# A change to a kernel

A Trainium2 kernel in raw Bass. Each change is traced through the code before it is run; then its result is given, and at the end why.

## The inputs

From the reference program:

~~~python
D_MODEL = 2048
BATCH = 1
SEQ = 128
DEPTH = 1
DEC_BATCH = 1
DEC_SEQ = 512
PAST_LEN = 128
GRID_W = 64
MIX_WIDTH = D_MODEL
GLA_WIDTH = MIX_WIDTH // 2
POOL_WIDTH = MIX_WIDTH - GLA_WIDTH
GLA_HEADS = 4
GLA_DV = GLA_WIDTH // GLA_HEADS
GLA_DK = GLA_DV // 2
GLA_KEY_WIDTH = GLA_HEADS * GLA_DK
GLA_GATE_RANK = 16
GLA_GATE_TEMP = 16.0
GLA_CHUNK = 64
POOL_WINDOWS = (2, 4, 8, 16)
POOL_GROUPS = len(POOL_WINDOWS)
POOL_GROUP_DIM = POOL_WIDTH // POOL_GROUPS
D_FF = ((8 * D_MODEL + 2) // 3 + 255) // 256 * 256
ALPHA = (2 * DEPTH) ** 0.25
BETA = (8 * DEPTH) ** -0.25
LN_EPS = 1e-5
Q_OFF = 0
K_OFF = Q_OFF + GLA_KEY_WIDTH
V_OFF = K_OFF + GLA_KEY_WIDTH
G_OFF = V_OFF + GLA_WIDTH
AF_OFF = G_OFF + GLA_WIDTH
AB_OFF = AF_OFF + GLA_GATE_RANK
P_OFF = AB_OFF + GLA_GATE_RANK
IN_WIDTH = P_OFF + POOL_WIDTH
kernel_name = 'hymba_gla_pool_dit_step'
_drawn_inputs = setup_inputs
def setup_inputs(seed: int = 0) -> dict:
    key = jax.random.key(seed)
    ks = jax.random.split(key, 22)
    nrm = lambda k, shape, s: jax.random.normal(k, shape, jnp.float32) * s
    return {
        'x_prompt': nrm(ks[0], (BATCH, SEQ, D_MODEL), 1.0),
        'x_sample': nrm(ks[1], (DEC_BATCH, DEC_SEQ, D_MODEL), 1.0),
        'state_gla': nrm(ks[2], (DEPTH, 2, DEC_BATCH, GLA_HEADS, GLA_DK, GLA_DV), 0.5),
        'c': nrm(ks[3], (DEC_BATCH, D_MODEL), 1.0),
        'c_ctx': nrm(ks[4], (D_MODEL,), 1.0),
        'ln_in_g': 1.0 + nrm(ks[5], (D_MODEL,), 0.05),
        'ln_in_b': nrm(ks[6], (D_MODEL,), 0.02),
        'w_ada': nrm(ks[7], (DEPTH, D_MODEL, 6 * D_MODEL), 0.5 * D_MODEL ** -0.5),
        'b_ada': nrm(ks[8], (DEPTH, 6 * D_MODEL), 0.02),
        'w_in': nrm(ks[9], (DEPTH, D_MODEL, IN_WIDTH), D_MODEL ** -0.5),
        'w_a2': nrm(ks[10], (DEPTH, 2, GLA_GATE_RANK, GLA_KEY_WIDTH), GLA_GATE_RANK ** -0.5),
        'b_a': nrm(ks[11], (DEPTH, 2, GLA_KEY_WIDTH), 0.5),
        'gla_norm_g': 1.0 + nrm(ks[12], (DEPTH, GLA_WIDTH), 0.05),
        'w_pool': nrm(ks[13], (DEPTH, POOL_GROUPS, POOL_GROUP_DIM, POOL_GROUP_DIM), POOL_GROUP_DIM ** -0.5),
        'pool_scale': 1.0 + nrm(ks[14], (DEPTH, POOL_WIDTH), 0.1),
        'w_out': nrm(ks[15], (DEPTH, MIX_WIDTH, D_MODEL), BETA * MIX_WIDTH ** -0.5),
        'ln1_g': 1.0 + nrm(ks[16], (DEPTH, D_MODEL), 0.05),
        'ln1_b': nrm(ks[17], (DEPTH, D_MODEL), 0.02),
        'w_gu': nrm(ks[18], (DEPTH, D_MODEL, 2 * D_FF), D_MODEL ** -0.5),
        'w_down': nrm(ks[19], (DEPTH, D_FF, D_MODEL), BETA * D_FF ** -0.5),
        'ln2_g': 1.0 + nrm(ks[20], (DEPTH, D_MODEL), 0.05),
        'ln2_b': nrm(ks[21], (DEPTH, D_MODEL), 0.02),
    }
def setup_inputs(seed=0):
    import zlib
    import numpy as np
    out = dict(_drawn_inputs(seed))
    spreads = {}
    factors = {'state_gla': 8.0,
     'gla_norm_g': 21.546,
     'pool_scale': 5.799,
     'ln1_b': 2.814,
     'ln2_b': 2.772}
    for name, (base, spread) in spreads.items():
        noise = np.random.default_rng([zlib.crc32(name.encode()), seed]).standard_normal(out[name].shape)
        drawn = base * np.exp(spread * noise) if base else spread * noise
        out[name] = __import__('jax').numpy.asarray(drawn.astype(out[name].dtype))
    for name, factor in factors.items():
        out[name] = (out[name] * factor).astype(out[name].dtype)
    return out
~~~

## The kernel

This version passes the check below. Parts that the changes do not touch are left out, as marked.

~~~python
import numpy as np
import concourse.bass as bass
from concourse import mybir
F32 = mybir.dt.float32
F32R = mybir.dt.float32r
U32 = mybir.dt.uint32
ALU = mybir.AluOpType
ACT = mybir.ActivationFunctionType
P = 128
D = 2048
KT = D // P
N_PROMPT, N_SAMPLE = 128, 512
T = N_PROMPT + N_SAMPLE
TT = T // P
HALF = T // 2
GRID_W = 64
ROWS = N_SAMPLE // GRID_W
HEADS, DK, DV = 4, 128, 256
# ... lines 19 to 33 left out
SC, SH = 0, 1
V_OFF, G_OFF, A_OFF, P_OFF = 1024, 2048, 3072, 3104
K_ARR = 2 * RANK + 1
def unit_plan():
# ... lines 38 to 41 left out
    def gate(h):
        return [("g", h, 0, G_OFF + h * DV), ("g", h, 1, G_OFF + h * DV + P)]
    plan += head(0)
    for h in range(1, HEADS):
        plan += gate(h - 1) + head(h)
    plan += [("p", j // 2, j % 2, P_OFF + j * P) for j in range(8)]
    plan += gate(HEADS - 1)
# ... lines 49 to 52 left out
C_IDENT, C_TRI, C_ONES, C_IND = 0, 128, 384, 512
C_EPS = 516
C_VEC = 517
V_NORM, V_PSC, V_LNIN, V_LN1, V_BADA, V_COND = 0, 8, 16, 48, 80, 144
# ... lines 57 to 60 left out
C_MV = C_STAT + 48
C_BL = C_MV + 40
# ... lines 63 to 69 stand in the diff
PAD = 8
PROW = GRID_W + 2 * PAD
PPR = N_PROMPT + 2 * PAD
S_XT, S_X = 0, 10240
# ... lines 74 to 77 left out
DG = 4
N_DG = FB // DG
# ... lines 80 to 82 left out
def down_unit(j):
    b, g = divmod(j, N_DG)
    return min(b, 3), g, ((0, TT), (0, TAIL), (TAIL, TT))[max(0, b - 2)]
HK = KT // 2
# ... lines 87 to 92 left out
N_PLAIN, ITEMS = 8 * PLAIN, 6 * PLAIN
# ... lines 94 to 96 left out
W_OF = (A11, A12, A12, A11, A21, A22, S1)
PLAIN_Q = (A11, A21, A12, A22)
PLAIN_PAIR, PLAIN_HALF = (0, 1, 1, 0), (0, 0, 1, 1)
PLAIN_BANK = ((1, 2), (3, 4), (5, 6), (7, 0))
TURN_V, TURN_S = (0, 6), (7, 3, 7, 5)
# ... lines 102 to 113 left out
H_SCORE, H_ROW = 0, 2048
F_A, F_B, F_SIL, F_HF = 0, 640, 960, 1280
# ... lines 116 to 124 stand in the diff
TURN_AFTER = {0: (0,), 1: (1,), 2: (2, 3), 3: (4,)}
FIRST_SLOT = (0, 1, 2, 3, 4, 5, 6, 7, 0, 1, 2, 5, 6, 7, 8, 0, 1, 2, 9, 6, 7, 8, 1, 6, 2, 9, 7, 8, 2, 9, 7, 8)
N_FIRST = 10
# ... lines 128 to 134 stand in the diff
    for n, (kind, h, j, _) in enumerate(PLAN):
        gap = [[], [], [], []]
        steps.append([n, gap])
    def put(n, quarter, *items):
        n, quarter = n + quarter // 4, quarter % 4
        steps[n][1][quarter].extend(items)
    where = {(k, h, j): n for n, (k, h, j, _) in enumerate(PLAN)}
    for h in range(HEADS):
        after_k = 4 * (where["k", h, 0] + 1)
        for at, item in ((1, ("wa", h, 0)), (2, ("state", h, 0)), (4, ("gate", h, 0)),
                         (5, ("vT", h, 0)), (6, ("cum", h, 0)), (8, ("score", h, 0)),
                         (9, ("vT", h, 1)), (10, ("outer", h, 0)), (12, ("mix", h, 0)),
                         (12, ("gate", h, 1)), (14, ("state", h, 1)), (14, ("final", h, 0)),
                         (15, ("cum", h, 1)), (17, ("score", h, 1)), (20, ("outer", h, 1)),
                         (23, ("mix", h, 1)), (24, ("final", h, 1)), (25, ("square", h, 0)),
                         (26, ("norm", h, 0)), (29, ("o_store", h, 0))):
            put(0, after_k + at, item)
    for j in range(8):
        put(where["p", j // 2, j % 2], 4, ("pool", j // 2, j % 2))
    for g in range(4):
# ... lines 155 to 168 stand in the diff
            flat.append(("main", n, quarter))
            if quarter == 3:
                flat.append(("evac", n, 0))
# ... lines 172 to 185 stand in the diff
    fills.extend(used)
    return out
FILLS = []
SCHEDULE = add_pairs(make_schedule(), FILLS)
USES = {(kind, a, b): uses for kind, a, b, uses in SCHEDULE}
def stage_uses():
    out = []
    for kind, a, b, _ in SCHEDULE:
        if kind == "evac" and PLAN[a][0] in "vg":
            out.append((PLAN[a][0],) + PLAN[a][1:3])
        if kind == "poolmm":
            out += [("y", a, 0), ("y", a, 1)]
    return out
STAGE = stage_uses()
STAGE_AT = {key: i for i, key in enumerate(STAGE)}
def spills_before(i, slot):
    return sum(1 for k in range(i) if k % 2 == slot and STAGE[k][0] != "v")
# ... lines 203 to 205 left out
def state_slot(d):
    pr, sa = chunk_order(d)
    slots = {pr[1]: 0}
    slots.update({c: 1 + j for j, c in enumerate(sa)})
# ... lines 210 to 213 left out
def backbone(nc, x_all, state_gla, w_ada, w_in_b, wa2, w_pool_l, w_out, w_gu_b, w_down, consts,
             vecs, rcnt, rows, y_all, new_state):
    xn_d = nc.dram_tensor("normed_scratch", (TT, P, D), F32, kind="Internal").ap()
    hid_d = nc.dram_tensor("hidden_scratch", (FB, P, T), F32, kind="Internal").ap()
    mix_d = nc.dram_tensor("mixed_scratch", (KT, P, T), F32, kind="Internal").ap()
    gs_d = nc.dram_tensor("silu_g_scratch", (8, P, T), F32, kind="Internal").ap()
    mod_d = nc.dram_tensor("gates_scratch", (2, 2, D), F32, kind="Internal").ap()
# ... lines 221 to 226 stand in the diff
    with nc.sbuf_tensor("x_raw", [P, 2 * KT * T], F32) as x_raw:
        pass
    x_hi = nc.alloc_sbuf_tensor("x_hi", [P, KT, T], F32R)
    x_lo = nc.alloc_sbuf_tensor("x_lo", [P, KT, T], F32R)
    raw_w = nc.alloc_sbuf_tensor("raw_w", [P, 2, UNIT], F32)
# ... lines 232 to 236 left out
    high = nc.alloc_sbuf_tensor("high", [P, HIGH], F32)
    ps = nc.alloc_psum_tensor("ps", [P, 8, 512], F32)
    flat_ps = ps[:, :, :].rearrange("p b c -> p (b c)")
    def sem(name):
        return nc.alloc_semaphore(name)
    def cols(c, n):
        return perm[:, c:c + n]
# ... lines 244 to 250 stand in the diff
        return 4 + half if n < EARLY else (2 * (n - EARLY) + half) % 3
    def w_part(part, u):
# ... lines 253 to 257 left out
    ident = cols(C_IDENT, P)
    ones = cols(C_ONES, P)
# ... lines 260 to 265 stand in the diff
    def tri(d):
        return cols(C_TRI + d * P, P)
    def mv(t, i, n=1):
        return cols(C_MV + 4 * t + i, n)
    def first_slot(i):
        if i < 8:
            at = 2 * D + STEP * i
            return x_raw[:, at:at + STEP].rearrange("p (k c) -> p k c", k=4)
        src = lo(S_X, STEP) if i == 8 else raw_w[:, 0, :]
        return src.rearrange("p (k c) -> p k c", k=4)
# ... lines 276 to 282 stand in the diff
    x_flat = [x[:, :, :].rearrange("p k c -> p (k c)") for x in (x_hi, x_lo)]
    u_raw, u_half = (x[:, W_U:W_U + 10240].rearrange("p (t k j c) -> p j k t c", t=TT, k=KT, j=2)
# ... lines 285 to 323 left out
        at = F_HF + T * (b % 2) + HALF * half
# ... lines 325 to 329 left out
    cond_ready = sem("cond_ready")
# ... lines 331 to 348 left out
    h_split = sem("h_split")
    w_hi_done = sem("w_hi_done")
# ... lines 351 to 358 stand in the diff
    softplus = sem("softplus")
    la_ready = sem("la_ready")
# ... lines 361 to 377 left out
    pa_ready = sem("pa_ready")
    pooled = sem("pooled")
# ... lines 380 to 387 stand in the diff
    u_in = [sem("u_in0"), sem("u_in1")]
    res_gain = sem("res_gain")
# ... lines 390 to 444 left out
        at = TAIL * P if j >= LAST_B else 0
# ... lines 446 to 451 left out
    x_rows = x_raw[:, 0:KT * T].rearrange("p (k c) -> p k c", c=T)
    ln2_row = [x_rows[:, 8 * i:8 * i + 8, TAIL * P:T] for i in range(2)]
    def folded_tile(t):
# ... lines 455 to 460 stand in the diff
        return lo(W_ROWS[nb % 2] + 1024 + 512 * i, 512)
    @block.sync
    def _(sp):
        sp.dma_start(perm[:, 0:C_VEC], consts).then_inc(consts_in, 16)
        sp.dma_start(vec(0, N_VEC), vecs).then_inc(consts_in, 16)
        def load_x(t):
            sp.dma_start(x_tile(t), x_t[t]).then_inc(x_in[t], 16)
        def load_first(i):
# ... lines 469 to 477 left out
            sp.dma_start(first_slot(n), w_ada_v[group, part, i % 4]).then_inc(first_in[n], 16)
        def load_unit(u, src):
            if u >= 2:
# ... lines 481 to 492 stand in the diff
            load_first(i)
            if i in X_AFTER:
# ... lines 495 to 499 left out
        sp.wait_ge(h_split, KT)
        for i in range(RING):
            load_ada(i)
        for kind, a, b, uses in SCHEDULE:
# ... lines 504 to 506 left out
            if kind == "main" and b == 2 and a + 3 < N_IN:
                load_unit(a + 3, w_in_b[a + 3])
# ... lines 509 to 522 stand in the diff
                    sp.wait_ge(filled[x], k + 1)
                sp.dma_start(low[0:K_ARR, L_WA:L_WA + 256].rearrange("p (d c) -> p d c", d=2),
                             wa2[:, :, a * DK:(a + 1) * DK]).then_inc(wa_in, 16)
            elif kind == "state":
                if g:
                    for x, k in USES["mix", (g - 1) // 2, (g - 1) % 2]:
                        sp.wait_ge(filled[x], k + 1)
# ... lines 530 to 537 left out
            elif kind == "main" and b == 3 and PLAN[a][0] == "p" and PLAN[a][2] == 0:
                g = PLAN[a][1]
                if g:
# ... lines 541 to 547 stand in the diff
        def load_mix(i):
            kt = KG_ORDER[i // 4] * 4 + i % 4
# ... lines 550 to 552 left out
            key = ("g", kt // 2, kt % 2) if kt < 8 else ("y", kt // 2 - 4, kt % 2)
            at = STAGE_AT[key]
# ... lines 555 to 560 left out
        def load_gates(nb):
# ... lines 562 to 567 left out
            for i, row in enumerate((6, 0, 1)):
                sp.dma_start(out_row(nb, i),
                             rows[row:row + 1, c].to_broadcast([P, 512])).then_inc(gate_in[nb % 2], 16)
        n_out = spills_before(len(STAGE), 0), spills_before(len(STAGE), 1)
        sp.wait_ge(pooled, 8)
        for x, k in USES["poolmm", 3, 0]:
            sp.wait_ge(filled[x], k + 1)
        load_mix(0)
        load_mix(1)
        for i in range(2, N_OUT):
            for m in range(4 * i - 6, min(4 * i - 2, KT)):
                load_mix(m)
            load_unit(N_IN + i, w_out_v[i // 4, KG_ORDER[i % 4]])
# ... lines 581 to 586 stand in the diff
                sp.wait_ge(state_out, 16 * 2 * HEADS)
            if i in (3, 4):
# ... lines 589 to 592 left out
            if i == 5:
                sp.wait_ge(mix_split, KT)
# ... lines 595 to 618 left out
        def load_hid(j):
# ... lines 620 to 626 left out
            src = hid_d[DG * (j % N_DG):DG * (j % N_DG) + DG].rearrange("k p c -> p k c")
            sp.dma_start(hid_raw(j), src[:, :, hid_cols(j)[0]]).then_inc(hid_in[j % 2], 16)
# ... lines 629 to 637 left out
        def store_hid(b):
            sp.wait_ge(gated, max(2 * PLAIN, 2 * b + 2))
            sp.dma_start(hid_d[b], high[:, F_HF + T * (b % 2):F_HF + T * (b % 2) + T]).then_inc(hid_out[b % 2], 16)
# ... lines 641 to 671 left out
        for j in range(N_DOWN):
# ... lines 673 to 679 left out
            if j == LAST_A + 4:
                sp.wait_ge(down_used, LAST_A)
                for i in range(2):
                    row = rows[4 + i:5 + i, :].rearrange("r (k c) -> r k c", k=8)
                    sp.dma_start(ln2_row[i], row.to_broadcast([P, 8, 256])).then_inc(tail_rows_in, 16)
# ... lines 685 to 690 left out
    @block.gpsimd
    def _(pool):
# ... lines 693 to 699 stand in the diff
            pool.wait_ge(quad_in[A21], 16 * (b + 2))
            pool.wait_ge(quad_in[A22], 16 * (b + 2))
            pool.wait_ge(prod_split, split)
            nc.gpsimd.tensor_tensor(quad(S1), quad(A21), quad(A22), ALU.add).then_inc(s1_formed, 1)
# ... lines 704 to 718 left out
    def _(act):
# ... lines 720 to 724 left out
        def split_in(u):
# ... lines 726 to 729 left out
            elif u >= 3:
                act.wait_ge(unit_used, u - 2 if u < 5 else u - 1)
# ... lines 732 to 737 stand in the diff
            act.wait_ge(moments, t + 1)
            nc.scalar.activation(mv(TT + t, 2), mv(TT + t, 1), ACT.Sqrt, bias=cols(C_EPS, 1)).then_inc(in_root, 1)
        def in_normalise(t):
            act.wait_ge(in_scale, t + 1)
            tile = x_tile(t)
            nc.scalar.activation(tile, tile, ACT.Identity, bias=mv(TT + t, 3),
                                 scale=mv(TT + t, 2)).then_inc(normed, 1)
        def first_row(i):
# ... lines 746 to 749 left out
            nc.scalar.activation(high[:, at:at + 512], ps[:, 6 + i % 2, :], ACT.Copy).then_inc(mod_rows, 1)
        def evac_turned_a(t):
            for b in (2, 3):
                act.wait_ge(turned, 4 * t + b + 1)
                nc.scalar.activation(xT[:, 4 * b:4 * b + 4, t * P:(t + 1) * P], tiles(ps[:, 2 + b, :]),
                                     ACT.Copy).then_inc(turned_out_a, 1)
# ... lines 756 to 764 left out
        for q in range(4):
# ... lines 766 to 770 left out
            for k in range(4 * q, 4 * q + 4):
# ... lines 772 to 778 left out
                nc.scalar.activation(tmp[:, N_PROMPT:T], xT[:, k, N_PROMPT:T], ACT.Identity,
                                     bias=fold[:, SH, k, 1:2], scale=fold[:, SC, k, 1:2]).then_inc(h_tmp, 1)
# ... lines 781 to 788 left out
        def stage_free(i):
            if i < 2:
                return
            key = STAGE[i - 2]
            if key[0] == "v":
                x, k = USES[("vT",) + key[1:]][0]
                act.wait_ge(filled[x], k + 1)
            else:
                act.wait_ge(spilled[i % 2], 16 * spills_before(i - 1, i % 2))
        def evac(n):
            kind, h, j, _ = PLAN[n]
            act.wait_ge(unit_used, n + 1)
            if n == 0:
                act.wait_ge(h_split, KT)
            if kind == "a":
# ... lines 804 to 806 left out
                ins.then_inc(zin_evac, 1)
            elif kind in "qk":
# ... lines 809 to 812 left out
                for half in range(2):
                    ins = nc.scalar.activation(half_of(dst, half), zin(n, half), ACT.Copy,
                                               scale=DK ** -0.5 if kind == "q" else 1.0)
                ins.then_inc(zin_evac, 1)
            elif kind == "v":
# ... lines 818 to 821 left out
                ins.then_inc(zin_evac, 1)
            elif kind == "g":
# ... lines 824 to 827 left out
                ins.then_inc(zin_evac, 1)
                act.wait_ge(zin_evac, n + 1)
                act.dma_start(gs_d[2 * h + j], stage_slot(i)).then_inc(spilled[i % 2], 16)
            else:
# ... lines 832 to 841 left out
                nc.scalar.activation(grid[:, first:ROWS, PAD:PAD + GRID_W],
                                     zin(n, 1).rearrange("p (r c) -> p r c", c=GRID_W),
                                     ACT.Copy).then_inc(zin_evac, 1)
        for kind, a, b, uses in SCHEDULE:
# ... lines 846 to 850 left out
            elif kind == "vT":
                x, k = uses[0]
                if a and b == 0:
                    for xx, kk in USES["mix", a - 1, 1]:
                        act.wait_ge(filled[xx], kk + 1)
                act.wait_ge(filled[x], k + 1)
                nc.scalar.activation(tiles(lo(L_V, TT * DV), DV)[:, :, b * P:(b + 1) * P],
                                     tiles(pair(x)), ACT.Copy).then_inc(drained[x], 1)
            elif kind == "gate":
# ... lines 860 to 862 left out
                nc.scalar.activation(e, pair(x), ACT.Abs).then_inc(drained[x], 1)
                act.wait_ge(drained[x], k + 1)
                link(nc.scalar.activation(e, e, ACT.Exp, scale=-1.0))
                nc.scalar.activation(e, e, ACT.Ln, bias=1.0).then_inc(softplus, 1)
            elif kind == "cum":
# ... lines 868 to 870 left out
                nc.scalar.activation(lo(L_E, T), pair(x), ACT.Exp).then_inc(expb, 1)
                nc.scalar.activation(lo(L_E3, T), lo(L_E3, T), ACT.Exp).then_inc(expd, 1)
                act.wait_ge(qe_done, g + 1)
                nc.scalar.activation(lo(L_E, T), pair(x), ACT.Exp,
                                     scale=-1.0).then_inc(drained[x], 1)
            elif kind == "score":
                x, k = uses[1]
                act.wait_ge(filled[x], k + 1)
                nc.scalar.activation(lo(L_LA, T), pair(x), ACT.Copy).then_inc(drained[x], 1)
            elif kind == "square":
                for x, k in USES["mix", a, 1]:
                    act.wait_ge(drained[x], k + 1)
                nc.scalar.activation(lo(L_E, 2 * T), lo(L_O, 2 * T), ACT.Square).then_inc(squared, 1)
            elif kind == "norm":
                x, k = uses[0]
                act.wait_ge(filled[x], k + 1)
                nc.scalar.activation(lo(L_LA, T), pair(x), ACT.Ln, scale=1.0 / DV,
                                     bias=cols(C_EPS, 1)).then_inc(drained[x], 1)
                act.wait_ge(drained[x], k + 1)
                nc.scalar.activation(lo(L_LA, T), lo(L_LA, T), ACT.Exp, scale=-0.5).then_inc(rms_done, 1)
            elif kind == "poolmm":
                for blk, (x, k) in enumerate(uses):
                    i = STAGE_AT["y", a, blk]
                    stage_free(i)
                    act.wait_ge(filled[x], k + 1)
                    nc.scalar.activation(stage_slot(i), pair(x), ACT.Copy,
# ... lines 897 to 915 stand in the diff
        for t in range(TT):
            act.wait_ge(u_in[0 if t < 2 else 1], 32 if t < 2 else 48)
            nc.scalar.activation(u_acc[:, t, :], u_acc[:, t, :], ACT.Identity, bias=mv(TT + t, 3),
                                 scale=mv(TT + t, 2)).then_inc(x_normed, 1)
        for u in range(N_IN + 4, FU):
            split_in(u)
        def prod_round(w):
# ... lines 923 to 941 left out
            src = quad(PLAIN_Q[w % 4] if w < ITEMS else W_OF[i])
            nc.scalar.activation(weight(0, w), src, ACT.Copy).then_inc(prod_hi, 1)
        def round_version(out, src):
            nc.scalar.activation(out, src, ACT.Copy).then_inc(ver_hi, 1)
        def fold_s(a):
            kt, half = turned_of("s", a)
            act.wait_ge(turned_s, a + 1)
            src = ps[:, turn_bank_s(a), 0:HALF]
            dst = (h11, h21, h22)[a // 4 if a < HK else 2]
            at = HALF * (kt % HK)
            if half == 0:
                nc.scalar.activation(dst[:, at:at + P], src[:, 0:P], ACT.Identity, bias=fold[:, SH, kt, 0:1],
                                     scale=fold[:, SC, kt, 0:1])
            skip = P if half == 0 else 0
            nc.scalar.activation(dst[:, at + skip:at + HALF], src[:, skip:HALF], ACT.Identity,
                                 bias=fold[:, SH, kt, 1:2], scale=fold[:, SC, kt, 1:2]).then_inc(folded_s, 1)
        def silu_plain(g):
# ... lines 959 to 962 left out
            nc.scalar.activation(out, ps[:, PLAIN_BANK[g][0], 0:HALF], ACT.Silu).then_inc(silu_done, 1)
# ... lines 964 to 966 left out
        def ln1_root(t):
            act.wait_ge(ln1_moments, t + 1)
            nc.scalar.activation(mv(t, 2), mv(t, 1), ACT.Sqrt, bias=cols(C_EPS, 1)).then_inc(ln1_rstd, 1)
        def ln1_normalise(t):
            act.wait_ge(ln1_scale, t + 1)
            nc.scalar.activation(u_acc[:, t, :], u_acc[:, t, :], ACT.Identity, bias=mv(t, 3),
                                 scale=mv(t, 2)).then_inc(ln1_normed, 1)
# ... lines 974 to 1074 left out
    def _(dve):
# ... lines 1076 to 1110 left out
        def fold_norm(v_off, k, n):
# ... lines 1112 to 1117 left out
            nc.vector.tensor_tensor(fold[:, SH, k:k + n], fold[:, SH, k:k + n],
                                    mod_col[:, SH, k:k + n], ALU.add).then_inc(folded, 1)
# ... lines 1120 to 1122 left out
        nc.vector.tensor_tensor(group_sum, group_sum, ident[:, 96:98], ALU.add).then_inc(sums_ready, 1)
# ... lines 1124 to 1148 left out
        def pool_tile(grp, j):
# ... lines 1150 to 1154 left out
            if jj >= 2:
                for x, k in USES["poolmm", grp - 1, 0]:
                    dve.wait_ge(filled[x], k + 1)
            if j == 0:
                dve.wait_ge(pool_in, 32 * (grp + 1))
            src, n, s, dst = lo(pa, PPR), PPR, 1, pb
            while s < w:
                n -= s
                link(nc.vector.tensor_tensor(lo(dst, n), src[:, 0:n], src[:, s:s + n], ALU.add))
                src, dst, s = lo(dst, n), (pc if dst == pb else pb), 2 * s
# ... lines 1165 to 1170 left out
            src, n, s, dst = grid, PROW, 1, pb
            while s < w:
# ... lines 1173 to 1175 left out
                src, dst, s = nxt, (pc if dst == pb else pb), 2 * s
            run = lo(dst, ROWS * GRID_W).rearrange("p (r c) -> p r c", r=ROWS)
            link(nc.vector.tensor_copy(run[:, 0, :], src[:, 0, at:at + GRID_W]))
            for r in range(1, ROWS):
                link(nc.vector.tensor_tensor(run[:, r, :], run[:, r - 1, :], src[:, r, at:at + GRID_W],
                                             ALU.add))
# ... lines 1182 to 1191 left out
            link(nc.vector.tensor_tensor(out[:, N_PROMPT:T], out[:, N_PROMPT:T], rc[:, N_PROMPT:T],
                                         ALU.mult))
            nc.vector.tensor_tensor(o2, o2, grid[:, :, PAD:PAD + GRID_W], ALU.subtract).then_inc(pooled, 1)
        heads_normed = 0
        for kind, a, b, uses in SCHEDULE:
# ... lines 1197 to 1202 stand in the diff
                slot = ADA[grp][2]
                dve.wait_ge(filled[x], k + 1)
                q = a % 4
                add_bias(2 + slot, q, mod_col[:, slot, 4 * q:4 * q + 4, :],
                         pair(x, 8).rearrange("p (k c) -> p k c", c=2), drained[x])
            elif kind == "gate":
                x, k = uses[0]
                dve.wait_ge(filled[x], k + 1)
                if heads_normed:
                    dve.wait_ge(o_normed, 2 * heads_normed)
                nc.vector.tensor_scalar(lo(L_LA, T), pair(x), 0.0, None, ALU.min).then_inc(gate_split, 1)
# ... lines 1214 to 1217 left out
            elif kind == "cum":
                x, k = uses[0]
                dve.wait_ge(filled[x], k + 1)
# ... lines 1221 to 1227 left out
                nc.vector.tensor_tensor(lo(L_QE, T), lo(L_Q, T), lo(L_E, T), ALU.mult).then_inc(qe_done, 1)
                dve.wait_ge(expd, g + 1)
                nc.vector.tensor_tensor(lo(L_E3, T), lo(L_K, T), lo(L_E3, T), ALU.mult).then_inc(kd_done, 1)
                dve.wait_ge(drained[x], k + 1)
                nc.vector.tensor_tensor(lo(L_KE, T), lo(L_K, T), lo(L_E, T), ALU.mult).then_inc(ke_done, 1)
            elif kind == "score":
                (xa, ka), (xb, kb) = uses
                dve.wait_ge(filled[xa], ka + 1)
                dve.wait_ge(filled[xb], kb + 1)
# ... lines 1237 to 1239 left out
                nc.vector.copy_predicated(tiles(masked), mask, tiles(pair(xa))).then_inc(drained[xa], 1)
                if b:
                    dve.wait_ge(drained[xa], ka + 1)
                    nc.vector.tensor_tensor(masked, masked, high[:, H_SCORE:H_SCORE + T],
                                            ALU.add).then_inc(scores_summed, 1)
            elif kind == "outer":
# ... lines 1246 to 1252 left out
                for i, c in enumerate(order):
                    x, k = uses[i // 4]
                    if i % 4 == 0:
                        dve.wait_ge(filled[x], k + 1)
# ... lines 1257 to 1267 left out
                    elif i % 4 == 3 or i == len(order) - 1:
                        ins.then_inc(drained[x], 1)
                        dve.wait_ge(drained[x], k + 1)
                    else:
                        link(ins)
            elif kind == "mix":
                for dv, (x, k) in enumerate(uses):
                    o = lo(L_O + dv * T, T)
                    dve.wait_ge(filled[x], k + 1)
# ... lines 1277 to 1280 left out
                    else:
                        xx, kk = USES["mix", a, 0][dv]
# ... lines 1283 to 1312 left out
        def prod_rest(n):
            dve.wait_ge(prod_hi, n + 1)
            src = quad(PLAIN_Q[n % 4] if n < ITEMS else W_OF[(n - ITEMS) % 7])
# ... lines 1316 to 1321 left out
        def evac_out(nb, t):
            i = TT * nb + t
            gate = gate_row(nb, 0 if t == 0 else 1)
            blk = u_acc[:, t, nb * 512:nb * 512 + 512]
            acc = ps[:, i % 7, :]
# ... lines 1327 to 1367 left out
        def fold_v(a):
            kt, half = turned_of("v", a)
            dve.wait_ge(turned_v, a + 1)
            src = ps[:, TURN_V[a % 2], 0:HALF]
# ... lines 1372 to 1508 left out
        def ready_rows(nb):
            dve.wait_ge(down_gates_in, 80 * (nb + 1))
            for i in range(2):
                row = high[:, G_GATE + 512 * i:G_GATE + 512 * i + 512]
# ... lines 1513 to 1525 left out
        def evac_down(nb, t):
# ... lines 1527 to 1529 left out
            acc = ps[:, (i + 7) % 8, :]
# ... lines 1531 to 1553 left out
        def gain_piece(t, i):
            tile, row = piece(t, i)
# ... lines 1556 to 1558 left out
        def bias_piece(t, i):
            tile, row = piece(t, i)
# ... lines 1561 to 1596 left out
    def _(pe):
        mm = nc.tensor.matmul
        pe.wait_ge(consts_in, 32)
        pe.wait_ge(cond_ready, 1)
# ... lines 1601 to 1609 left out
        def ada_step(bank, tile, m, done):
            for j in range(4):
                ins = mm(ps[32 * j:32 * j + 32, bank, :], cond_pad[:, 4 * m + j, :], tile[:, j, :],
                         start=m == 0, stop=m == 3)
            ins.then_inc(done, 1)
        def main_part(n, b):
            part = KG_ORDER[b] if n == N_IN - 1 else b
            for half in range(2):
                for k in range(4 * part, 4 * part + 4):
# ... lines 1619 to 1626 left out
                    if n >= EARLY and first:
                        i = 2 * (n - EARLY) + half
                        pe.wait_ge(zin_evac, 1 if i < 2 else 2 if i == 2 else 4 + (i - 3) // 2)
# ... lines 1630 to 1644 left out
        used = [0] * N_FIRST
        for i in range(FIRST_STEPS):
# ... lines 1647 to 1649 left out
            pe.wait_ge(first_in[n], 16 * used[n])
            if m == 0 and i >= 8:
                pe.wait_ge(mod_cols, i // 4 - 1)
            ada_step(6 + i // 4 % 2, first_slot(n), m, first_used)
# ... lines 1654 to 1659 left out
            if q and i % 8 in (2, 5, 7):
                u = (2, 5, 7).index(i % 8)
                pe.wait_ge(split_done, u + 1)
                main_part(u, q - 1)
        for u in range(EARLY):
            main_part(u, 3)
        def pair_mm(x, n, c, w, rhs, start, stop, **kw):
            return mm(pair(x, 1024)[:, c:c + n], w, rhs, start=start, stop=stop, **kw)
# ... lines 1668 to 1675 stand in the diff
                if b == 0:
# ... lines 1677 to 1690 stand in the diff
                pe.wait_ge(zin_evac, n + 1)
                take(x, k)
                src = L_STAGE + (STAGE_AT["v", a, b] % 2) * T
                for t in range(TT):
                    ins = nc.tensor.transpose(pair(x)[:, t * P:(t + 1) * P], lo(src + t * P, P), ident)
                ins.then_inc(filled[x], 1)
            elif kind == "gate":
                x, k = uses[0]
                pe.wait_ge(zin_evac, 1)
                pe.wait_ge(ones_row, 1)
# ... lines 1701 to 1705 left out
                ins.then_inc(filled[x], 1)
            elif kind == "cum":
# ... lines 1708 to 1712 left out
                ins.then_inc(filled[x], 1)
            elif kind == "score":
# ... lines 1715 to 1719 left out
                ins.then_inc(filled[xb], 1)
# ... lines 1721 to 1724 left out
                ins.then_inc(filled[xa], 1)
            elif kind == "outer":
                xs, ks = USES["score", a, b][1]
                pe.wait_ge(drained[xs], ks + 1)
                for xv, kv in (USES["vT", a, 0][0], USES["vT", a, 1][0]):
                    pe.wait_ge(drained[xv], kv + 1)
                pr, sa = chunk_order(b)
                order = pr + sa[:-1]
                for i, c in enumerate(order):
# ... lines 1734 to 1740 left out
                    if i % 4 == 3 or i == len(order) - 1:
                        ins.then_inc(filled[x], 1)
            elif kind == "mix":
# ... lines 1744 to 1746 left out
                for xo, ko in USES["outer", a, b]:
                    pe.wait_ge(drained[xo], ko + 1)
                for dv, (x, k) in enumerate(uses):
# ... lines 1750 to 1759 left out
                    ins.then_inc(filled[x], 1)
            elif kind == "norm":
# ... lines 1762 to 1767 left out
                ins.then_inc(filled[x], 1)
            elif kind == "poolmm":
                pe.wait_ge(pooled, 2 * a + 2)
                pe.wait_ge(pool_in, 32 * (a + 1))
                for blk, (x, k) in enumerate(uses):
# ... lines 1773 to 1775 left out
                            ins = pair_mm(x, n, c, lo(L_WP + c2 * 256 + blk * P, P),
                                          lo(L_POOLED + c2 * T + c, n), c2 == 0, c2 == 1)
# ... lines 1778 to 1797 stand in the diff
                u = N_IN + 4 * nb + kg
                s = (u - 1) % 2
                pe.wait_ge(split_done, u + 1)
                for t in range(TT):
# ... lines 1802 to 1804 left out
                    for k in range(4):
# ... lines 1806 to 1813 left out
                        mm(ps[:, i % 7, :], xh, rh, start=begin, stop=False)
                        mm(ps[:, i % 7, :], xh, rl, start=False, stop=False)
# ... lines 1816 to 1949 left out
def kernel(x_prompt, x_sample, state_gla, c, c_ctx, ln_in_g, ln_in_b, w_ada, b_ada, w_in, w_a2, b_a,
# ... lines 1951 to 1958 left out
    def col(v):
# ... lines 1960 to 1997 left out
~~~

## The check

Each version is built for the chip and then run in the instruction-level simulator with its race detector on. The run must end, and the outputs must be finite and agree with the reference within bounds. A version can fail by a data race, a semaphore race, a deadlock, NaN or inf, wrong values, a read of memory that it has not written, or a refusal by the build. The simulator fills memory that was never written with NaN and refuses most reads of bytes that still belong to an earlier tile.

## Change 1, to the kernel above

~~~diff
--- before.py
+++ after.py
@@ -63,7 +63,8 @@
 C_DEC = C_BL + NCH
 C_SUM = C_DEC + NCH
 C_COND = C_SUM + 2
-N_PERM = C_COND + 32 * KT
+C_CS = C_COND + 32 * KT
+N_PERM = C_CS + 2 * KT
 L_Q, L_K, L_V, L_LA, L_E, L_E3 = 0, 640, 1280, 2560, 3200, 3840
 L_QE, L_KE, L_ST, L_O, L_AT, L_WA = 4480, 5120, 5760, 8320, 9600, 10240
 L_PA, L_PB, L_PC, L_POOLED, L_RC, L_WP, L_STAGE = 10496, 11280, 11920, 12560, 13840, 14480, 14992
@@ -116,9 +117,12 @@
 G_GATE, G_BIAS, G_LN = 0, 1024, 1536
 HIGH = 2560
 STEP = 2048
+ADA_ACC = (640, 1152, 1664)
 SECTIONS = ((1, SC), (0, SH))
 FIRST_STEPS = 32
-RING = 2
+RING = 4
+RING_LAG = 2
+HALF_STEP = 1024
 ADA = [(2, "row", 0), (4, "col", SC), (3, "col", SH), (5, "row", 1)]
 X_AFTER = {0: 2, 1: 3, 2: 4}
 UNIT_AFTER = {7: 0, 8: 1, 11: 2, 31: 3}
@@ -128,7 +132,8 @@
 EARLY = 3
 W_THIRD = 12288
 N_ADA = 16
-ADA_STEPS = 4 * N_ADA
+ADA_PARTS = 8
+ADA_STEPS = ADA_PARTS * N_ADA
 ADA_FROM, ADA_TO = 12, 92
 def make_schedule():
     steps = []
@@ -155,14 +160,14 @@
         put(where["p", g, 1], 7, ("poolmm", g, 0))
     for i in range(ADA_STEPS):
         at = ADA_FROM + i * (ADA_TO - ADA_FROM) // ADA_STEPS
-        put(0, at, ("ada", i // 4, i % 4))
-        if i % 4 == 3:
-            put(0, at, ("adarow", i // 4, 0))
-            if ADA[i // 16][1] == "col":
-                put(0, at + 1, ("adacol", i // 4, 0))
+        a, m = divmod(i, ADA_PARTS)
+        put(0, at, ("ada", a, m))
+        if m == ADA_PARTS - 1:
+            if ADA[a // 4][1] == "col":
+                put(0, at + 5, ("adacol", a, 0))
             else:
-                put(0, at + 1, ("adasum", i // 4, 0))
-                put(0, at + 2, ("row_store", i // 4, 0))
+                put(0, at + 5, ("adasum", a, 0))
+                put(0, at + 6, ("row_store", a, 0))
     flat = []
     for n, gap in steps:
         for quarter in range(4):
@@ -172,14 +177,14 @@
             flat.extend(gap[quarter])
     return flat
 def add_pairs(flat, fills):
-    used = [0, 0]
-    need = {"gate": "A", "cum": "B", "score": "AB", "outer": "ABA", "mix": "AB", "norm": "A",
-            "vT": "B", "poolmm": "AB", "adasum": "B", "adacol": "A"}
+    used = [0, 0, 0]
+    need = {"gate": "A", "cum": "B", "score": "AB", "outer": "ABC", "mix": "AB", "norm": "A",
+            "vT": "B", "poolmm": "AB", "adasum": "C", "adacol": "C"}
     out = []
     for kind, a, b in flat:
         uses = []
         for c in need.get(kind, ""):
-            x = "AB".index(c)
+            x = "ABC".index(c)
             uses.append((x, used[x]))
             used[x] += 1
         out.append((kind, a, b, uses))
@@ -221,6 +226,7 @@
     x_t = x_all.rearrange("(t p) d -> t p d", p=P)
     y_t = y_all.rearrange("(t p) d -> t p d", p=P)
     w_ada_v = w_ada.rearrange("(m k p) (g q c) -> g q m p k c", p=P, k=4, g=6, q=4)
+    w_ada_h = w_ada.rearrange("(m k p) (g q c) -> g q m p k c", p=P, k=2, g=6, q=4)
     w_out_v = w_out.rearrange("(kg k p) (nb c) -> nb kg p k c", kg=4, k=4, p=P, nb=4)
     w_down_v = w_down.rearrange("(g k p) (nb c) -> nb g p k c", g=N_DG, k=DG, p=P, nb=4)
     perm = nc.alloc_sbuf_tensor("perm", [P, N_PERM], F32)
@@ -244,7 +250,8 @@
     def lo(c, n):
         return low[:, c:c + n]
     def pair(x, n=T):
-        return flat_ps[:, (4 + 2 * x) * 512:(4 + 2 * x) * 512 + n]
+        at = (4, 6, 3)[x] * 512
+        return flat_ps[:, at:at + n]
     def main_bank(n, half):
         if n < 2:
             return 2 * n + half
@@ -260,6 +267,8 @@
     vec = lambda off, n: cols(C_VEC + off, n)
     cond_pad = cols(C_COND, 32 * KT).rearrange("p (k c) -> p k c", c=32)
     group_sum = cols(C_SUM, 2)
+    def indicator(c):
+        return cols(C_IND + 2 * c, 2)
     mod_col = cols(C_MOD, 64).rearrange("p (s k c) -> p s k c", s=2, c=2)
     fold = cols(C_FOLD, 64).rearrange("p (s k c) -> p s k c", s=2, c=2)
     b_ada_col = vec(V_BADA, 64).rearrange("p (s k) -> p s k", s=4)
@@ -276,7 +285,13 @@
     def x_tile(t):
         return lo(S_X + t * D, D) if t < 3 else x_raw[:, (t - 3) * D:(t - 2) * D]
     def ring_slot(i):
-        return lo(L_PA + (i % RING) * STEP, STEP).rearrange("p (k c) -> p k c", k=4)
+        return lo(L_PA + (i % RING) * HALF_STEP, HALF_STEP).rearrange("p (k c) -> p k c", k=2)
+    def cond_of(k, c):
+        return cols(C_CS + 2 * k + c, 1)
+    def acc_pool(a):
+        return high[:, ADA_ACC[a % 2]:ADA_ACC[a % 2] + 512]
+    def acc_vec(a):
+        return cols(C_COND, 512) if a % 2 else high[:, ADA_ACC[2]:ADA_ACC[2] + 512]
     FIRST_USES = [[i for i in range(FIRST_STEPS) if FIRST_SLOT[i] == n] for n in range(N_FIRST)]
     xT = lo(S_XT, 10240).rearrange("p (k c) -> p k c", k=KT)
     u_acc = lo(W_U, 10240).rearrange("p (t c) -> p t c", t=TT)
@@ -351,8 +366,8 @@
     split_done = sem("split_done")
     unit_used = sem("unit_used")
     zin_evac = sem("zin_evac")
-    filled = [sem("pair_a_filled"), sem("pair_b_filled")]
-    drained = [sem("pair_a_drained"), sem("pair_b_drained")]
+    filled = [sem("pair_a_filled"), sem("pair_b_filled"), sem("bank_c_filled")]
+    drained = [sem("pair_a_drained"), sem("pair_b_drained"), sem("bank_c_drained")]
     ones_row = sem("ones_row")
     wa_in = sem("wa_in")
     gate_split = sem("gate_split")
@@ -380,8 +395,8 @@
     pool_in = sem("pool_in")
     last_part = sem("last_part")
     ada_in = [sem(f"ada_in{i}") for i in range(RING)]
-    ada_used = sem("ada_used")
-    ada_row = sem("ada_row")
+    ada_pool = sem("ada_pool")
+    ada_vec = sem("ada_vec")
     row_out = sem("row_out")
     mix_in = [sem("mix_in0"), sem("mix_in1")]
     mix_split = sem("mix_split")
@@ -455,6 +470,11 @@
         return u_acc[:, t, :].rearrange("p (k c) -> p k c", k=8)
     def scan_index(h, d):
         return 2 * h + d
+    def sum_of(a):
+        key = ("adasum" if ADA[a // 4][1] == "row" else "adacol", a, 0)
+        return USES[key][0]
+    def rows_before(a):
+        return sum(1 for i in range(a) if ADA[i // 4][1] == "row")
     def gate_row(nb, i):
         return lo((S_TMP if nb == 3 else W_ROWS[nb % 2]) + 512 * i, 512)
     def out_row(nb, i):
@@ -481,12 +501,13 @@
                 sp.wait_ge(split_done, u - 1)
             sp.dma_start(raw_w[:, u % 2, :], src).then_inc(raw_in[u % 2], 16)
         def load_ada(i):
-            a = i // 4
+            a, m = divmod(i, ADA_PARTS)
             if i >= RING:
-                sp.wait_ge(ada_used, i - RING + 1)
+                sp.wait_ge(ada_pool, 2 * (i - RING + 1))
+                sp.wait_ge(ada_vec, 2 * (i - RING + 1))
             else:
                 sp.wait_ge(unit_used, EARLY)
-            sp.dma_start(ring_slot(i), w_ada_v[ADA[a // 4][0], a % 4, i % 4]).then_inc(ada_in[i % RING], 16)
+            sp.dma_start(ring_slot(i), w_ada_h[ADA[a // 4][0], a % 4, m]).then_inc(ada_in[i % RING], 16)
         load_x(0)
         load_x(1)
         for i in range(FIRST_STEPS):
@@ -509,14 +530,14 @@
             elif kind == "main" and b == 2 and a + 3 < N_IN + 2:
                 load_unit(a + 3, w_out_v[0, KG_ORDER[a + 3 - N_IN]])
             elif kind == "ada":
-                i = 4 * a + b
-                if i + RING < ADA_STEPS:
-                    load_ada(i + RING)
+                i = ADA_PARTS * a + b + RING - RING_LAG
+                if RING <= i < ADA_STEPS:
+                    load_ada(i)
             elif kind == "row_store":
                 x, k = USES["adasum", a, 0][0]
                 sp.wait_ge(drained[x], k + 1)
                 sp.dma_start(mod_d[ADA[a // 4][2], :, (a % 4) * 512:(a % 4) * 512 + 512],
-                             high[0:2, H_ROW:H_ROW + 512]).then_inc(row_out, 16)
+                             acc_pool(a)[0:2, :]).then_inc(row_out, 16)
             elif kind == "wa":
                 if a:
                     x, k = USES["gate", a - 1, 1][0]
@@ -541,7 +562,8 @@
                     for x, k in USES["poolmm", g - 1, 0]:
                         sp.wait_ge(filled[x], k + 1)
                 else:
-                    sp.wait_ge(ada_used, ADA_STEPS)
+                    sp.wait_ge(ada_pool, 2 * ADA_STEPS)
+                    sp.wait_ge(ada_vec, 2 * ADA_STEPS)
                 sp.dma_start(lo(L_RC, T), rcnt[g:g + 1, :].to_broadcast([P, T])).then_inc(pool_in, 16)
                 sp.dma_start(lo(L_WP, 512).rearrange("p (c d) -> p c d", c=2),
                              w_pool_l[g]).then_inc(pool_in, 16)
@@ -581,6 +603,7 @@
             if i == 3:
                 for x in range(2):
                     sp.wait_ge(spilled[x], 16 * n_out[x])
+                for x in range(3):
                     sp.wait_ge(drained[x], FILLS[x])
                 sp.wait_ge(o_out, 16 * HEADS)
                 sp.wait_ge(row_out, 16 * 8)
@@ -693,7 +716,27 @@
         nc.gpsimd.memset(cols(C_COND, 32 * KT), 0.0).then_inc(cond_zero, 1)
         pool.wait_ge(h_split, KT)
         nc.gpsimd.memset(low[2 * RANK:K_ARR, L_AT:L_AT + T], 1.0).then_inc(ones_row, 1)
-        pool.wait_ge(ada_used, ADA_STEPS)
+        pool.wait_ge(cond_ready, 1)
+        for i in range(ADA_STEPS):
+            a, m = divmod(i, ADA_PARTS)
+            acc, src = acc_pool(a), ring_slot(i)
+            if m == 0 and a >= 2:
+                x, k = sum_of(a - 2)
+                pool.wait_ge(filled[x], k + 1)
+                if ADA[(a - 2) // 4][1] == "row":
+                    pool.wait_ge(row_out, 16 * rows_before(a - 1))
+            pool.wait_ge(ada_in[i % RING], 16 * (i // RING + 1))
+            for j in range(2):
+                if i or j:
+                    pool.wait_ge(ada_pool, 2 * i + j)
+                if m == 0 and j == 0:
+                    ins = nc.gpsimd.tensor_scalar(acc, src[:, j, :], cond_of(0, 0), None, ALU.mult)
+                else:
+                    ins = nc.gpsimd.scalar_tensor_tensor(acc, src[:, j, :], cond_of(2 * m + j, 0), acc, ALU.mult,
+                                                         ALU.add)
+                ins.then_inc(ada_pool, 1)
+        pool.wait_ge(ada_pool, 2 * ADA_STEPS)
+        pool.wait_ge(ada_vec, 2 * ADA_STEPS)
         nc.gpsimd.memset(lo(L_PA, PPR + ROWS * PROW), 0.0).then_inc(pads_zero, 1)
         for b in range(PLAIN + 1, FB):
             n, split = b - PLAIN, ITEMS + 7 * (b - PLAIN)
@@ -732,6 +775,7 @@
             nc.scalar.activation(w_part(0, u), raw_w[:, s, :], ACT.Copy).then_inc(w_hi_done, 1)
         act.wait_ge(consts_in, 32)
         act.wait_ge(cond_zero, 1)
+        nc.scalar.activation(cols(C_CS, 2 * KT), vec(V_COND, 32), ACT.Silu)
         nc.scalar.activation(cond_pad[:, :, 0:2], vec(V_COND, 32).rearrange("p (k c) -> p k c", c=2),
                              ACT.Silu).then_inc(cond_ready, 1)
         def in_rooted(t):
@@ -897,19 +941,10 @@
                                          scale=vec(V_PSC + 2 * a + blk, 1)).then_inc(drained[x], 1)
                     act.wait_ge(drained[x], k + 1)
                     act.dma_start(mix_d[8 + 2 * a + blk], stage_slot(i)).then_inc(spilled[i % 2], 16)
-            elif kind == "adarow":
-                act.wait_ge(ada_used, 4 * a + 4)
-                rows_out = sum(1 for i in range(a) if ADA[i // 4][1] == "row")
-                if a and ADA[(a - 1) // 4][1] == "row":
-                    act.wait_ge(row_out, 16 * rows_out)
-                elif a:
-                    xx, kk = USES["adacol", a - 1, 0][0]
-                    act.wait_ge(filled[xx], kk + 1)
-                nc.scalar.activation(high[:, H_ROW:H_ROW + 512], ps[:, 3, :], ACT.Copy).then_inc(ada_row, 1)
             elif kind == "adasum":
                 x, k = uses[0]
                 act.wait_ge(filled[x], k + 1)
-                nc.scalar.activation(high[0:2, H_ROW:H_ROW + 512], pair(x, 512)[0:2, :],
+                nc.scalar.activation(acc_pool(a)[0:2, :], pair(x, 512)[0:2, :],
                                      ACT.Copy).then_inc(drained[x], 1)
         split_in(N_IN + 2)
         split_in(N_IN + 3)
@@ -1197,6 +1232,22 @@
             g = scan_index(a, b) if kind in ("gate", "cum", "score", "outer", "mix") else 0
             if kind == "main" and b == 0 and a and a != 2:
                 split_rest(3 if a == 1 else a + 1)
+            elif kind == "ada":
+                i = ADA_PARTS * a + b
+                acc, src = acc_vec(a), ring_slot(i)
+                if b == 0 and a >= 2:
+                    x, k = sum_of(a - 2)
+                    dve.wait_ge(filled[x], k + 1)
+                dve.wait_ge(ada_in[i % RING], 16 * (i // RING + 1))
+                for j in range(2):
+                    if i or j:
+                        dve.wait_ge(ada_vec, 2 * i + j)
+                    if b == 0 and j == 0:
+                        ins = nc.vector.tensor_scalar(acc, src[:, j, :], cond_of(0, 1), None, ALU.mult)
+                    else:
+                        ins = nc.vector.scalar_tensor_tensor(acc, src[:, j, :], cond_of(2 * b + j, 1), acc, ALU.mult,
+                                                             ALU.add)
+                    ins.then_inc(ada_vec, 1)
             elif kind == "adacol":
                 x, k = uses[0]
                 grp = a // 4
@@ -1668,8 +1719,8 @@
         def take(x, k):
             if k:
                 pe.wait_ge(drained[x], k)
-            elif x == 0:
-                pe.wait_ge(zin_evac, EARLY)
+            elif x != 1:
+                pe.wait_ge(zin_evac, EARLY if x == 0 else 2)
         for kind, a, b, uses in SCHEDULE:
             g = scan_index(a, b) if kind in ("gate", "cum", "score", "outer", "mix") else 0
             if kind == "main":
@@ -1677,14 +1728,6 @@
                     pe.wait_ge(split_done, a + 1)
                 if a >= EARLY:
                     main_part(a, b)
-            elif kind == "ada":
-                i = 4 * a + b
-                if i == 0:
-                    pe.wait_ge(zin_evac, 2)
-                elif b == 0:
-                    pe.wait_ge(ada_row, a)
-                pe.wait_ge(ada_in[i % RING], 16 * (i // RING + 1))
-                ada_step(3, ring_slot(i), b, ada_used)
             elif kind == "vT":
                 x, k = uses[0]
                 n = [i for i, p in enumerate(PLAN) if p[:3] == ("v", a, b)][0]
@@ -1778,20 +1821,24 @@
                     ins.then_inc(filled[x], 1)
             elif kind == "adasum":
                 x, k = uses[0]
-                pe.wait_ge(ada_row, a + 1)
+                pe.wait_ge(ada_pool, 2 * ADA_PARTS * (a + 1))
+                pe.wait_ge(ada_vec, 2 * ADA_PARTS * (a + 1))
                 take(x, k)
-                mm(pair(x, 512)[0:2, :], group_sum, high[:, H_ROW:H_ROW + 512],
-                   start=True, stop=True).then_inc(filled[x], 1)
+                for c, acc in enumerate((acc_pool(a), acc_vec(a))):
+                    ins = mm(pair(x, 512)[0:2, :], indicator(c), acc, start=c == 0, stop=c == 1)
+                ins.then_inc(filled[x], 1)
             elif kind == "adacol":
                 x, k = uses[0]
-                pe.wait_ge(ada_row, a + 1)
+                pe.wait_ge(ada_pool, 2 * ADA_PARTS * (a + 1))
+                pe.wait_ge(ada_vec, 2 * ADA_PARTS * (a + 1))
                 take(x, k)
                 for kk in range(4):
-                    ins = mm(pair(x, 8)[:, 2 * kk:2 * kk + 2], high[:, H_ROW + kk * P:H_ROW + (kk + 1) * P],
-                             group_sum, start=True, stop=True)
+                    for c, acc in enumerate((acc_pool(a), acc_vec(a))):
+                        ins = mm(pair(x, 8)[:, 2 * kk:2 * kk + 2], acc[:, kk * P:(kk + 1) * P], indicator(c),
+                                 start=c == 0, stop=c == 1)
                 ins.then_inc(filled[x], 1)
         pe.wait_ge(zin_evac, N_IN)
-        for x in range(2):
+        for x in range(3):
             pe.wait_ge(drained[x], FILLS[x])
         for nb in range(4):
             for kg in range(4):
~~~

### Trace

1. The hunks, in order.
 - Constants: `C_CS`, 32 more columns in `perm`; `ADA_ACC = (640, 1152, 1664)`; `RING = 4`, `RING_LAG = 2`, `HALF_STEP = 1024`; `ADA_PARTS = 8`, so `ADA_STEPS` = 128.
 - Schedule: `adarow` goes; `adasum`/`adacol` come 5 quarters after the last part, `row_store` 6 after.
 - `add_pairs`: a third resource C (bank 3) for the third `outer` fill, `adasum` and `adacol`.
 - Views: `w_ada_h`, `pair`, `indicator`, `cond_of`, `acc_pool`, `acc_vec`, `ring_slot`, `sum_of`, `rows_before`.
 - Semaphores: `filled`/`drained` of three, `ada_pool`, `ada_vec`; `ada_used` and `ada_row` go.
 - Sync: ring loads, `row_store` source, waits before the pool loads and in the output phase.
 - GpSimd accumulates condition 0, Vector condition 1; ScalarE writes `C_CS`; PE sums partitions with `indicator(c)`.

2. Shapes. `w_ada_h` with k=2 gives m=8; a slot is [128, 2, 512], 1024 words. Part m, row j holds input rows (2m+j)*128+p. The scalar is `cond_of(2 * m + j, c)`, column `C_CS + 2k + c`, the same order as the `V_COND` view "p (k c)". The last, m=7 j=1, is k=15, columns 30 and 31 of 32. Ring slots span 10496 to 14592, exactly the old two slots of 2048. SBUF growth is 128 bytes.

3. Is `C_CS` written before it is read? ScalarE writes it after `consts_in` 32, just before the activation that increments `cond_ready`. The Trainium skill's PSUM page gives ScalarE's queue as strict FIFO, with engine updates firing on completion. GpSimd waits `cond_ready`. Vector reaches it through `ada_in`, which follows `unit_used` EARLY, which follows PE's own `cond_ready` wait. Ordered.

4. Accumulators. `acc_pool` covers high 640..1152 and 1152..1664; even `acc_vec` covers 1664..2176; H_SCORE ends at 640. Odd `acc_vec` is `cols(C_COND, 512)`, exactly `cond_pad`. Does PE still read `cond_pad`? Only `ada_step` does, and its one remaining caller is the first phase. Every ring load follows `unit_used` 3, incremented after that phase on PE. `ada_in` carries the order to Vector. The first phase's mod rows in `high` are under the same order.

5. Each accumulate reads the former result: GpSimd waits `ada_pool` 2i+j and Vector `ada_vec` 2i+j. For i=0, j=0 nothing precedes; i=1, j=0 waits 2; i=127, j=1 waits 255. The start operation at m=0 is a plain multiply, so nothing unwritten is read.

6. Ring reuse. `load_ada(4)` at step 2 waits both counters for 2, so part 0 is read. `load_ada(127)` at step 125 waits 248, parts 0 to 123, the last being that slot's former part. Each slot has its own `ada_in`, with waits of 16*(i//4+1). One load per slot is in flight.

7. Bank 3 as C. Main unit 1, half 1 used bank 3; `take` with x=2, k=0 waits `zin_evac` 2. Units from 3 use banks 0 to 2. Does the third `outer` fill fit one bank? `state_slot` shows two prompt chunks, and 512/64 gives eight sample chunks; `pr + sa[:-1]` is nine. Uses 0 and 1 take four each, and the third takes one: 256 columns, within 512. The base of `pair(2, 1024)` is column 1536, and only its first 256 columns are touched. Fits.

8. Drains of C come from Vector (`outer`, `adacol`) and ScalarE (`adasum`). PE waits `drained[2]` k before fill k, so there is one outstanding drain. Every `filled[2]` is a PE increment in schedule order. The end waits cover three resources on PE and sync.

9. PE sums. `adasum`: out [2, 512], lhsT [128, 2], c=0 starts, c=1 accumulates. `adacol`: kk=1 starts in the bank where kk=0 finished; the skill's PSUM page says a start clears bits, not data, and no kk group is open across another. Both operands are fp32, and both counters are waited for 16(a+1), all parts of a. `C_IND` spans four columns up to `C_EPS`, two per condition; its contents are in left-out lines.

10. Accumulator reuse. ScalarE overwrites rows 0:2 of `acc_pool(a)` after `filled`, so PE has read them. `row_store` waits `drained`. GpSimd at a+2 waits `filled` and, for a row item, `row_out`. At a=2 that is 16; a=5, 64; a=14, 80; each includes item a-2. Vector's buffer is not stored, so `filled` is enough.

11. Can the wait of 16 at a=2 be met by increments of stores 0 and 1 mixed? Both share `row_out`, and the old wait between rows is gone. Step 15 sits at quarter 21, so `row_store` 1 sits at 27. Steps 16 to 23 sit at quarters 22 to 26, before it on sync. Step 23 issues load 25, which waits `ada_pool` 44; GpSimd must have finished part 21, beyond its `row_out` wait at part 16. Store 1 is therefore issued after that wait has passed. Eight steps are exactly five quarters, so the pattern repeats. At the end, store 14 (quarter 92) follows load 127's wait of 248, past part 120. Closed on every schedule.

12. Does that lag close a cycle? Store 0 is at quarter 22, put before step 16 of that quarter. Before it, sync needs at most load 17, waiting 28, which is part 13. GpSimd's part 16 needs `adasum` 0 (quarter 21) and store 0; both wait only on parts up to 7. Load 20 at step 18 waits 34, after store 0. Vector's step 16 waits `adasum` 0, earlier in PE's order. For columns, `adacol` 4 is at 41 and step 48 at 42: same. No cycle.

13. Pads. `memset` of `L_PA` waits both counters for 256, as do the first `L_RC`/`L_WP` loads, the tail overlapped by the ring. Vector's pool tile waits `pool_in`, following the GpSimd reads. The first p unit is near quarter 92, after step 127 at 91.

14. Operands. GpSimd touches only SBUF here. Is `nc.gpsimd.scalar_tensor_tensor` legal? The Trainium skill does not say for that instruction; the printed lines show nothing against it. `tensor_scalar` with a [P, 1] scalar has the normal form.

15. Weighing. The riskiest new access is GpSimd's overwrite of `acc_pool` while row stores share `row_out`; `load_ada`'s wait on `ada_pool` ahead of the next `row_store` closes it. What remains is the unseen `C_IND` contents, unseen users of `high`, and the GpSimd instruction. No printed line leads to a failure, so the forecast is a pass.

Verdict before the run: it passes the check (chance of passing: 77 in 100).

### Result

The version was refused by the build.

~~~text
ValueError: I-1543: Engine Pool is invalid for TensorScalarPtr instruction. Must be DVE. A scalar_tensor_tensor runs only on the Vector engine (DVE), and the compiler refuses the program. Use nc.vector.scalar_tensor_tensor
  line 2041, in kernel: backbone(nc, **args)
  line 714, in backbone: @block.gpsimd
  line 735, in _: ins = nc.gpsimd.scalar_tensor_tensor(acc, src[:, j, :], cond_of(2 * m + j, 0), acc, ALU.mult,
~~~

## Trying a fix

The build refuses the instruction at line 735: `nc.gpsimd.scalar_tensor_tensor` becomes a TensorScalarPtr of a form that only the Vector engine may run. The change added this call for every row of condition 0 but each item's first. Step 14 asked about its legality and let it pass. The first row's `tensor_scalar`, emitted earlier, drew no message. A repair can keep the sum on GpSimd, using a multiply, then an add, with 240 such rows. The product needs space outside the ring slot, since Vector reads that slot too. The ring ends at 10496 + 4 * 1024 = 14592 and `L_STAGE` begins at 14992, so 256 columns fit, used twice per row. No other printed GpSimd line uses the refused instruction.

~~~diff
--- before.py
+++ after.py
@@ -287,4 +287,6 @@
     def ring_slot(i):
         return lo(L_PA + (i % RING) * HALF_STEP, HALF_STEP).rearrange("p (k c) -> p k c", k=2)
+    def ada_product():
+        return lo(L_PA + RING * HALF_STEP, 256)
     def cond_of(k, c):
         return cols(C_CS + 2 * k + c, 1)
@@ -398,4 +400,5 @@
     ada_pool = sem("ada_pool")
     ada_vec = sem("ada_vec")
+    ada_scaled = sem("ada_scaled")
     row_out = sem("row_out")
     mix_in = [sem("mix_in0"), sem("mix_in1")]
@@ -718,4 +721,5 @@
         nc.gpsimd.memset(low[2 * RANK:K_ARR, L_AT:L_AT + T], 1.0).then_inc(ones_row, 1)
         pool.wait_ge(cond_ready, 1)
+        scaled = 0
         for i in range(ADA_STEPS):
             a, m = divmod(i, ADA_PARTS)
@@ -733,6 +737,16 @@
                     ins = nc.gpsimd.tensor_scalar(acc, src[:, j, :], cond_of(0, 0), None, ALU.mult)
                 else:
-                    ins = nc.gpsimd.scalar_tensor_tensor(acc, src[:, j, :], cond_of(2 * m + j, 0), acc, ALU.mult,
-                                                         ALU.add)
+                    for at in (0, 256):
+                        if at:
+                            pool.wait_ge(ada_scaled, scaled)
+                        nc.gpsimd.tensor_scalar(ada_product(), src[:, j, at:at + 256], cond_of(2 * m + j, 0), None,
+                                                ALU.mult).then_inc(ada_scaled, 1)
+                        scaled += 1
+                        pool.wait_ge(ada_scaled, scaled)
+                        ins = nc.gpsimd.tensor_tensor(acc[:, at:at + 256], acc[:, at:at + 256], ada_product(),
+                                                      ALU.add)
+                        if at == 0:
+                            ins.then_inc(ada_scaled, 1)
+                            scaled += 1
                 ins.then_inc(ada_pool, 1)
         pool.wait_ge(ada_pool, 2 * ADA_STEPS)
~~~

GpSimd now uses only `tensor_scalar` and `tensor_tensor`. `ada_scaled` orders the operations of a row, and `ada_pool` still counts one per row, so every outside wait keeps its meaning. The product columns follow `ada_in` and precede the `L_WP` load, which waits for all 256 rows. One semaphore is added and no SBUF. The unseen contents of `C_IND`, users of `high` and faults hidden by the refusal remain the main risks; a pass is likelier than not. Chance of passing: 72 in 100.

The patched version failed with a data race.

~~~text
RaceCondition: Serialization hazard (Pool instruction with Q7 core 0 writing SBUF partitions 32-47 then Pool instruction with Q7 core 2 writing SBUF partitions 32-47): the earlier instruction is Pool instruction #6 and engine Pool is only synchronized with Pool instructions through #5 when the current instruction issues; two Q7 cores both reading, or both writing, the same 16 SBUF partitions at the same time can corrupt data and hang the Pool engine (seen on trn2 hardware). Make the Pool engine wait for the earlier instruction's completion before it issues the current one.
Earlier instruction:
I-1538 :  PL Memset wait:S[h_split]>=16 out=[dt.float32@low_set+533888:[[16384, 1], [1, 640]]] mode=Const constant=1065353216  update:S[ones_row]++1
Current instruction:
[cut]
~~~

### A second try, on top of the first

The first fault is gone: the program builds and runs. The refusal had hidden another one. Pool instruction #6 is the memset of `low[2 * RANK:K_ARR, ...]`, which waits `h_split` 16 and raises `ones_row`. It starts at partition 32, so Q7 core 0 writes there. The current instruction is cut, but the next compute lines in GpSimd's order are the accumulation's, on all partitions, where core 2 owns 32-47. Pool is synchronized only through #5. Before the change, GpSimd next waited for `ada_used`, which PE raised, likely after its own `ones_row` wait. The change put the loop there with only `cond_ready`, which says nothing of #6. The repair must wait for #6 itself, before the loop: `ones_row` 1. After the loop, the count of 512 less 256, that is `ada_pool` 256, already covers the pads' memset.

~~~diff
--- before.py
+++ after.py
@@ -720,4 +720,5 @@
         pool.wait_ge(h_split, KT)
         nc.gpsimd.memset(low[2 * RANK:K_ARR, L_AT:L_AT + T], 1.0).then_inc(ones_row, 1)
+        pool.wait_ge(ones_row, 1)
         pool.wait_ge(cond_ready, 1)
         scaled = 0
~~~

`ones_row` is raised once, by the memset itself, so a wait for 1 means that its write has completed before any full-width Pool operation issues. The memset needs only `h_split`, so the wait closes no cycle. Later Pool operations start at partition 0 and are chained by `ada_pool` and `ada_scaled`. The run stopped early, so `C_IND`, the use of `high` and the ordering of the rings remain untested; a pass is still likelier than not. Chance of passing: 71 in 100.

The patched version passed the check.

The run confirms that the patched version keeps both accumulations in order and gives right values; it was not run on a chip. The patch cures both faults and gives up the fused multiply-add on GpSimd. "`ada_pool` 256" is 2 * `ADA_STEPS`, not "512 less 256". "With only `cond_ready`" omits the `ada_in` wait. GpSimd also keeps its memsets. "Before any full-width Pool operation issues" holds only for later ones: the memset of `cols(C_COND, 32 * KT)` covers all partitions and comes before #6. "Start at partition 0" guesses at `quad`'s left-out lines, and the printed `quad` addition waits on `quad_in` and `prod_split`, not on `ada_pool` or `ada_scaled`.

## Why change 1 failed

The build's message gives the first rule: a `scalar_tensor_tensor` runs only on Vector. Before the change, no printed GpSimd line used it.

The race report gives the second: GpSimd's cores are counted from an operand's start partition, so operands with different starts can put two cores on the same partitions; where both read or both write them, the later instruction must wait for the earlier to complete. Before the change, the wait for all ring steps likely covered this.

The trace in hindsight. Step 14 missed the fault that stopped the build. It asked "Is `nc.gpsimd.scalar_tensor_tensor` legal?" and closed on the absence of a printed objection. The passing kernel's printed GpSimd lines use only `memset` and a plain `tensor_tensor`, and the Trainium skill's Vector page names `scalar_tensor_tensor` among that engine's instructions. An open risk was owed there, above the shared `row_out` that step 15 called riskiest. Step 15 did list the instruction as remaining, yet gave it little weight.

Step 5 hid the second fault: "For i=0, j=0 nothing precedes" holds for the accumulator, but on Pool a memset from partition 32 precedes. Step 3 had ordered only the data of `C_CS`. The place to stop was the removed wait on `ada_used`: it had likely ordered more than the ring. The orderings of steps 6, 11 and 12 were exercised in the patched version, which passed.

To carry over. When a change moves arithmetic to GpSimd, check each instruction form against that engine before tracing any semaphore. A fused `scalar_tensor_tensor` belongs to Vector only, even where a plain `tensor_tensor` is accepted on GpSimd. Then check whether an earlier Pool instruction that no wait covers starts at another partition, so that two different cores both read or both write the same partitions, and wait for its completion if so.
